# A change to a kernel

A Trainium2 kernel in Tile for eight cores. Each change is traced through the code before it is run; then its result is given, and at the end why.

## The inputs

From the reference program:

~~~python
D_MODEL = 2048
BATCH = 1
SEQ = 256
DEPTH = 1
D_SSM = 1024
SSM_GROUP = 16
N_SSM_GROUPS = D_SSM // SSM_GROUP
SSM_STATE = 64
DT_MIN = 1e-3
DT_MAX = 1e-1
N_HEADS = 8
HEAD_DIM = 128
D_ATT = N_HEADS * HEAD_DIM
Q_BLOCK = 128
N_BRANCHES = 2
D_IN_PROJ = D_SSM + 3 * D_ATT + N_BRANCHES * D_MODEL
N_EXPERT_GROUPS = 4
EXPERTS_PER_GROUP = 8
N_EXPERTS = N_EXPERT_GROUPS * EXPERTS_PER_GROUP
TOP_K_IN_GROUP = 2
D_FF_EXPERT = 512
EPS = 1e-6
kernel_name = "hybrid_s5_stickbreaking_hmoe_block"
~~~

The reference program's inputs, by name, type and shape, before any split over the cores:

~~~text
x: bfloat16 [1, 256, 2048]
attn_norm_g: bfloat16 [1, 2048]
w_in: bfloat16 [1, 2048, 8192]
lambda_re: bfloat16 [1, 64, 64]
lambda_im: bfloat16 [1, 64, 64]
log_dt: bfloat16 [1, 64]
ssm_b_re: bfloat16 [1, 64, 64, 16]
ssm_b_im: bfloat16 [1, 64, 64, 16]
ssm_c_re: bfloat16 [1, 64, 16, 64]
ssm_c_im: bfloat16 [1, 64, 16, 64]
ssm_d: bfloat16 [1, 1024]
w_glu: bfloat16 [1, 1024, 1024]
q_norm_g: bfloat16 [1, 128]
k_norm_g: bfloat16 [1, 128]
w_branch_ssm: bfloat16 [1, 1024, 2048]
w_branch_att: bfloat16 [1, 1024, 2048]
w_out: bfloat16 [1, 2048, 2048]
ffn_norm_g: bfloat16 [1, 2048]
router_group_w: bfloat16 [1, 2048, 4]
router_group_b: bfloat16 [1, 4]
router_expert_w: bfloat16 [1, 2048, 32]
router_expert_b: bfloat16 [1, 32]
expert_w_gate: bfloat16 [1, 32, 2048, 512]
expert_w_up: bfloat16 [1, 32, 2048, 512]
expert_w_down: bfloat16 [1, 32, 512, 2048]
~~~

## The kernel

This version passes the check below.

~~~python
from concourse import mybir
import concourse.bass as bass
from concourse.kernels.custom_comms.mesh import tile_mesh_allgather_device, tile_mesh_alltoall_device
ACT = mybir.ActivationFunctionType
ALU = mybir.AluOpType
AX = mybir.AxisListType
f32, bf, f16 = mybir.dt.float32, mybir.dt.bfloat16, mybir.dt.float16
u32 = mybir.dt.uint32
G8 = [list(range(8))]
C8 = ("core_a", "core_b", "hbm")
EPS = 1e-6
MAGIC = 12582912.0
TWO_PI = 6.283185
LIM = 64
DEPTH = 4
def input_shard_spec():
    return {
        "lambda_re": (None, C8, None), "lambda_im": (None, C8, None), "log_dt": (None, C8),
        "ssm_b_re": (None, C8, None, None), "ssm_b_im": (None, C8, None, None),
        "ssm_c_re": (None, C8, None, None), "ssm_c_im": (None, C8, None, None),
        "ssm_d": (None, C8), "w_glu": (None, None, C8),
        "w_branch_ssm": (None, None, C8), "w_branch_att": (None, None, C8), "w_out": (None, None, C8),
        "router_group_w": (None, C8, None), "router_expert_w": (None, C8, None),
        "expert_w_gate": (None, C8, None, None), "expert_w_up": (None, C8, None, None),
        "expert_w_down": (None, C8, None, None),
    }
def kernel(tc, ins, outs):
    with tc.manual_schedule():
        body(tc, ins, outs)
def body(tc, ins, outs):
    nc = tc.nc
    V, S, T, P, Q = nc.vector, nc.scalar, nc.tensor, nc.gpsimd, nc.sync
    out = outs[0]
    ROW = COL = lambda j: {}
    SYNC = mybir.DependencyInfo(mybir.DependencyClass.Sync, mybir.DependencyReason.DATA)
    def allgather(dst, src, pat, stream):
        tile_mesh_allgather_device(tc, dst, src, pat, replica_groups=G8, stream=stream)
    cst = tc.alloc_tile_pool(name="cst", bufs=1)
    psum = tc.alloc_tile_pool(name="ps", bufs=1, space=bass.MemoryType.PSUM)
    def bank(k, name, shape=(128, 512), dt=f32):
        return psum.tile(list(shape), dt, name=name, tag=f"b{k}")
    def tile(name, shape, dt_=f32, tag=None, bufs=None):
        kw = {} if bufs is None else {"bufs": bufs}
        return cst.tile(list(shape), dt_, name=name, tag=tag or name, **kw)
    def tt(o, a, b, op, eng=None):
        (eng or V).tensor_tensor(out=o, in0=a, in1=b, op=op)
    dmy = tile("dmy", [128, 512], bf)
    V.memset(dmy[:], 0.0)
    def warm(n, bk, after=None, name="w"):
        pw = bank(bk, f"warm{name}")
        for _ in range(n):
            i = T.matmul(pw[:], lhsT=dmy[:, 0:128], rhs=dmy[:], start=True, stop=True)
            if after is not None:
                tc.add_manual_dep(i.ins, after.ins.name, SYNC, reason="warm")
    warm(9, 6, name="0")
    flight = []
    def big(**kw):
        i = Q.dma_start(**kw)
        if len(flight) >= DEPTH:
            tc.add_manual_dep(i.ins, flight[-DEPTH].ins.name, SYNC, reason="depth")
        flight.append(i)
        return i
    def small(name, shape, src, eng=P):
        b = tile(name + "_b", shape, bf)
        eng.dma_start(out=b[:], in_=src)
        return b
    S.preload_act_table_set("natural_log_exp_and_others")
    io = tile("io", [128, 256])
    P.iota(io[:], pattern=[[1, 256]], base=0, channel_multiplier=0, allow_small_or_imprecise_dtypes=True)
    ip = tile("ip", [128, 1])
    P.iota(ip[:], pattern=[[0, 1]], base=0, channel_multiplier=1, allow_small_or_imprecise_dtypes=True)
    lrb = small("lr", [128, 4], ins["lambda_re"][0].rearrange("(j g) p -> (g p) j", g=2), eng=S)
    lib = small("li", [128, 4], ins["lambda_im"][0].rearrange("(j g) p -> (g p) j", g=2), eng=S)
    ldt_b = tile("ldt_b", [128, 4], bf)
    for g in range(2):
        P.dma_start(out=ldt_b[64 * g:64 * g + 64, :],
                    in_=ins["log_dt"][0].rearrange("(j g) -> g j", g=2)[g].partition_broadcast(64))
    xt = [tile(f"x{t}", [128, 2048], bf, f"xa{t}") for t in range(2)]
    for h in range(2):
        for t in range(2):
            Q.dma_start(out=xt[t][:, 1024 * h:1024 * h + 1024], in_=ins["x"][0, 128 * t:128 * t + 128, 1024 * h:1024 * h + 1024])
    g1b = small("g1", [16, 128], ins["attn_norm_g"][0].rearrange("(j p) -> j p", p=128), eng=S)
    cre = small("cre", [128, 64], ins["ssm_c_re"][0].rearrange("g h p -> (g h) p"))
    cim = small("cim", [128, 64], ins["ssm_c_im"][0].rearrange("g h p -> (g h) p"))
    bre = small("bre", [128, 4, 16], ins["ssm_b_re"][0].rearrange("(j g) p h -> (g p) j h", g=2))
    bim = small("bim", [128, 4, 16], ins["ssm_b_im"][0].rearrange("(j g) p h -> (g p) j h", g=2))
    pid = nc.sync.partition_id()
    w_in = ins["w_in"][0]
    def load_win(name, base, w, tag=None):
        tl = tile(name, [128, 16, w], bf, tag)
        for h in range(2):
            src = w_in[1024 * h:1024 * h + 1024, bass.ds(pid * w + base, w)]
            big(out=tl[:, 8 * h:8 * h + 8, :], in_=src.rearrange("(j p) c -> p j c", p=128))
        return tl
    wu = load_win("wu", 0, 128)
    wq = load_win("wq", 1024, 128)
    wk = load_win("wk", 2048, 128)
    wv = load_win("wv", 3072, 128)
    def rowload(name, src, kt, w, step, tag=None):
        tl = tile(name, [128, kt, w], bf, tag)
        s_ = src.rearrange("(j p) c -> p j c", p=128)
        for h in range(0, kt, step):
            big(out=tl[:, h:h + step, :], in_=s_[:, h:h + step, :])
        return tl
    gqb = small("gq", [128, 1], ins["q_norm_g"][0].unsqueeze(1), eng=Q)
    gkb = small("gk", [128, 1], ins["k_norm_g"][0].unsqueeze(1), eng=Q)
    dskb = small("dsk", [128, 1], ins["ssm_d"][0].unsqueeze(1), eng=Q)
    wga = load_win("wga", 6144, 256)
    wgs = load_win("wgs", 4096, 256)
    rwb, rbb = tile("rwb", [128, 2, 36], bf), tile("rbb", [128, 36], bf)
    xo = tile("xo", [128, 2, 256], bf)
    Q.dma_start(out=xo[:], in_=ins["x"][0][:, bass.ds(pid * 256, 256)].rearrange("(t p) c -> p t c", p=128))
    g2b = small("g2", [16, 128], ins["ffn_norm_g"][0].rearrange("(j p) -> j p", p=128), eng=Q)
    g2o_b = small("g2o", [128, 2], ins["ffn_norm_g"][0, bass.ds(pid * 256, 256)].rearrange("(j p) -> p j", p=128), eng=Q)
    Q.dma_start(out=rwb[:, :, 0:4], in_=ins["router_group_w"][0].rearrange("(j p) c -> p j c", p=128))
    Q.dma_start(out=rwb[:, :, 4:36], in_=ins["router_expert_w"][0].rearrange("(j p) c -> p j c", p=128))
    Q.dma_start(out=rbb[:, 0:4], in_=ins["router_group_b"][0].partition_broadcast(128))
    Q.dma_start(out=rbb[:, 4:36], in_=ins["router_expert_b"][0].partition_broadcast(128))
    wglu = rowload("wglu", ins["w_glu"][0], 8, 128, 8)
    wba = rowload("wba", ins["w_branch_att"][0], 8, 256, 4)
    wbs = rowload("wbs", ins["w_branch_ssm"][0], 8, 256, 4)
    wo = rowload("wo", ins["w_out"][0], 16, 256, 4)
    GU = ("expert_w_gate", "expert_w_up")
    def load_gu(e, tags):
        per = 32 // len(tags)
        got = []
        for n, tg_ in enumerate(tags):
            c, k0 = divmod(n * per, 16)
            tl = tile(f"gu{e}_{n}", [128, per, 512], bf, tg_)
            src = ins[GU[c]][0, e].rearrange("(j p) c -> p j c", p=128)
            for h in range(0, per, 2):
                big(out=tl[:, h:h + 2, :], in_=src[:, k0 + h:k0 + h + 2, :])
            got.append(tl)
        return lambda c, kt: got[(c * 16 + kt) // per][:, (c * 16 + kt) % per, :]
    gu = [load_gu(0, [f"E0{n}" for n in range(8)])]
    idf = tile("idf", [128, 128])
    V.tensor_scalar(out=idf[:], in0=io[:, 0:128], scalar1=ip[:], scalar2=None, op0=ALU.is_equal)
    idb = tile("idb", [128, 128], bf)
    V.tensor_copy(out=idb[:], in_=idf[:])
    hpi = tile("hpi", [128, 1])
    V.memset(hpi[:], 1.5707963)
    pm2, gi = tile("pm2", [128, 2]), tile("gi", [128, 8])
    P.tensor_scalar(out=gi[:], in0=io[:, 0:8], scalar1=16.0, scalar2=ip[:], op0=ALU.mult, op1=ALU.subtract)
    P.tensor_scalar(out=gi[:], in0=gi[:], scalar1=0.0, scalar2=None, op0=ALU.is_le)
    alt = tile("alt", [128, 4, 2])
    P.memset(alt[:, :, 0:1], 1.0)
    P.memset(alt[:, :, 1:2], -1.0)
    tt(gi[:], gi[:], alt[:].rearrange("p a b -> p (a b)"), ALU.mult, P)
    sm2 = tile("sm2", [128, 2])
    P.tensor_scalar(out=sm2[:, 1:2], in0=ip[:], scalar1=64.0, scalar2=None, op0=ALU.is_ge)
    P.tensor_scalar(out=sm2[:, 0:1], in0=ip[:], scalar1=64.0, scalar2=None, op0=ALU.is_lt)
    onesf = tile("onesf", [128, 128])
    P.memset(onesf[:], 1.0)
    def t4(name):
        return tile(name, [128, 4])
    lr, li, dt, a0, mag, fr, frt = (t4(n) for n in ("lr", "li", "dt", "a0", "mag", "fr", "frt"))
    V.tensor_copy(out=lr[:], in_=lrb[:])
    V.tensor_copy(out=li[:], in_=lib[:])
    S.activation(out=dt[:], in_=ldt_b[:], func=ACT.Exp)
    tt(a0[:], lr[:], dt[:], ALU.mult)
    S.activation(out=mag[:], in_=a0[:], func=ACT.Exp)
    V.scalar_tensor_tensor(out=fr[:], in0=li[:], scalar=1.0 / 6.283185307179586, in1=dt[:], op0=ALU.mult, op1=ALU.mult)
    def wrap(dst, src, tmp):
        V.tensor_scalar(out=tmp, in0=src, scalar1=MAGIC, scalar2=None, op0=ALU.add)
        V.tensor_scalar(out=tmp, in0=tmp, scalar1=MAGIC, scalar2=None, op0=ALU.subtract)
        V.tensor_tensor(out=dst, in0=src, in1=tmp, op=ALU.subtract)
    wrap(fr[:], fr[:], frt[:])
    sc1 = tile("sc1", [128, 2, 4])
    den, t1, t2, cr, ci, ar, ai = (t4(n) for n in ("den", "t1", "t2", "cr", "ci", "ar", "ai"))
    fa = t4("fa")
    S.activation(out=fa[:], in_=fr[:], func=ACT.Abs)
    S.activation(out=sc1[:, 0, :], in_=fr[:], func=ACT.Sin, scale=TWO_PI)
    S.activation(out=sc1[:, 1, :], in_=fa[:], func=ACT.Sin, scale=-TWO_PI, bias=hpi[:])
    ssq, rstd = tile("ssq", [128, 2]), tile("rstd", [128, 2])
    sqj = tile("sqj", [128, 2048], bf, "zGt")
    sqk = tile("sqk", [128, 2048], bf, "E17")
    S.activation(out=sqj[:], in_=xt[1][:], func=ACT.Square, accum_out=ssq[:, 1:2])
    V.scalar_tensor_tensor(out=sqk[:], in0=xt[0][:], scalar=1.0, in1=xt[0][:], op0=ALU.mult, op1=ALU.mult,
                           accum_out=ssq[:, 0:1])
    V.tensor_reduce(out=pm2[:, 0:1], in_=gi[:], axis=AX.X, op=ALU.add)
    tt(t1[:], lr[:], lr[:], ALU.mult, P)
    tt(t2[:], li[:], li[:], ALU.mult, P)
    tt(den[:], t1[:], t2[:], ALU.add, P)
    V.reciprocal(out=den[:], in_=den[:])
    tt(ar[:], mag[:], sc1[:, 1, :], ALU.mult, P)
    P.tensor_scalar(out=ar[:], in0=ar[:], scalar1=1.0, scalar2=None, op0=ALU.subtract)
    tt(ai[:], mag[:], sc1[:, 0, :], ALU.mult, P)
    tt(t1[:], ar[:], lr[:], ALU.mult, P)
    tt(t2[:], ai[:], li[:], ALU.mult, P)
    tt(cr[:], t1[:], t2[:], ALU.add, P)
    tt(cr[:], cr[:], den[:], ALU.mult, P)
    tt(t1[:], ai[:], lr[:], ALU.mult, P)
    tt(t2[:], ar[:], li[:], ALU.mult, P)
    tt(ci[:], t1[:], t2[:], ALU.subtract, P)
    tt(ci[:], ci[:], den[:], ALU.mult, P)
    P.tensor_scalar(out=pm2[:, 1:2], in0=pm2[:, 0:1], scalar1=-1.0, scalar2=1.0, op0=ALU.mult, op1=ALU.add)
    ph, pht = tile("ph", [128, 4, 256]), tile("pht", [128, 4, 256])
    SN, CS = tile("SN", [128, 4, 256]), tile("CS", [128, 4, 256])
    def sincos(h):
        r = slice(2 * h, 2 * h + 2)
        S.activation(out=SN[:, r], in_=ph[:, r], func=ACT.Sin, scale=TWO_PI)
        S.activation(out=pht[:, r], in_=ph[:, r], func=ACT.Abs)
        S.activation(out=CS[:, r], in_=pht[:, r], func=ACT.Sin, scale=-TWO_PI, bias=hpi[:])
    BT, CT = tile("BT", [128, 2, 128]), tile("CT", [128, 3, 128], bf)
    bb1, bb2 = tile("bb1", [128, 4, 16]), tile("bb2", [128, 4, 16])
    cblk = tile("cblk", [128, 2, 2, 64], bf)
    for n, c_ in enumerate((cre, cim)):
        for g in range(2):
            P.tensor_scalar(out=cblk[:, n, g, :], in0=c_[:], scalar1=pm2[:, g:g + 1], scalar2=None, op0=ALU.mult)
    bblk = tile("bblk", [128, 2, 4, 2, 16])
    for n, (x1, y1, x2, y2, op) in enumerate(((bre, cr, bim, ci, ALU.subtract), (bim, cr, bre, ci, ALU.add))):
        tt(bb1[:], x1[:], y1[:].unsqueeze(2).to_broadcast([128, 4, 16]), ALU.mult, P)
        tt(bb2[:], x2[:], y2[:].unsqueeze(2).to_broadcast([128, 4, 16]), ALU.mult, P)
        tt(bb1[:], bb1[:], bb2[:], op, P)
        for g in range(2):
            P.tensor_scalar(out=bblk[:, n, :, g, :], in0=bb1[:], scalar1=sm2[:, g:g + 1], scalar2=None, op0=ALU.mult)
    def flip_b():
        pt = bank(7, "flipb", (128, 2, 128))
        for n in range(2):
            T.transpose(pt[:, n, :], bblk[:, n].rearrange("p j g h -> p (j g h)"), idf[:])
        S.copy(out=BT[:], in_=pt[:])
    def flip_c():
        pt = bank(6, "flipc", (128, 2, 128), bf)
        for n in range(2):
            T.transpose(pt[:, n, :], cblk[:, n].rearrange("p g c -> p (g c)"), idb[:])
        S.copy(out=CT[:, 0, :], in_=pt[:, 0, :])
        S.mul(out=CT[:, 1:3, :], in_=pt[:], mul=-1.0)
    CrP, CrM, CiM = (CT[:, i, :] for i in range(3))
    g1 = tile("g1", [128, 16])
    pg1 = bank(7, "pg1", (128, 16), bf)
    hT = tile("hT", [128, 16, 256], f16, "hx0")
    hL = tile("hL", [128, 16, 256], bf, "hx1")
    pxt = []
    for b in range(4):
        pt = bank(b, f"xtr{b}", (128, 4, 256), bf)
        pxt.append(pt)
        for k in range(4):
            kt = 4 * b + k
            for t in range(2):
                T.transpose(pt[:, k, 128 * t:128 * t + 128], xt[t][:, 128 * kt:128 * kt + 128], idb[:])
        if b == 0:
            T.transpose(pg1[:], g1b[:], idb[0:16, 0:16])
            V.tensor_copy(out=g1[:], in_=pg1[:])
    def ht(kt, on_v):
        src = pxt[kt // 4][:, kt % 4, :]
        if on_v:
            V.tensor_scalar(out=hT[:, kt, :], in0=src, scalar1=g1[:, kt:kt + 1], scalar2=None, op0=ALU.mult)
        else:
            S.activation(out=hT[:, kt, :], in_=src, func=ACT.Copy, scale=g1[:, kt:kt + 1])
    def hl(kt, eng=None):
        if eng is P:
            hm = tile(f"hm{kt}", [128, 256], f32, ("tga", "tgs")[kt % 2])
            S.activation(out=hm[:], in_=pxt[kt // 4][:, kt % 4, :], func=ACT.Copy, scale=g1[:, kt:kt + 1])
            tt(hL[:, kt, :], hm[:], hT[:, kt, :], ALU.subtract, P)
            return
        V.scalar_tensor_tensor(out=hL[:, kt, :], in0=pxt[kt // 4][:, kt % 4, :], scalar=g1[:, kt:kt + 1],
                                        in1=hT[:, kt, :], op0=ALU.mult, op1=ALU.subtract)
    def inv_rms(dst, src, n):
        V.tensor_scalar(out=dst, in0=src, scalar1=1.0 / n, scalar2=EPS, op0=ALU.mult, op1=ALU.add)
        S.activation(out=dst, in_=dst, func=ACT.Ln)
        S.activation(out=dst, in_=dst, func=ACT.Exp, scale=-0.5)
    S.preload_act_table_set("natural_log_exp_and_others")
    inv_rms(rstd[:], ssq[:], 2048.0)
    for kt in range(16):
        ht(kt, kt // 4 != 2)
    pu = bank(4, "pu", (128, 256))
    for kt in range(16):
        T.matmul(pu[:], lhsT=wu[:, kt, :], rhs=hT[:, kt, :], start=kt == 0, stop=kt == 15)
    flip_c()
    warm(3, 5, name="u")
    diag = tile("diag", [128, 2, 128], f32, "yT")
    for t in range(2):
        V.tensor_scalar(out=diag[:, t, :], in0=idf[:], scalar1=rstd[:, t:t + 1], scalar2=None, op0=ALU.mult)
    for j in range(4):
        V.tensor_scalar(out=ph[:, j, :], in0=io[:], scalar1=fr[:, j:j + 1], scalar2=None, op0=ALU.mult)
    V.tensor_scalar(out=pht[:], in0=ph[:], scalar1=MAGIC, scalar2=None, op0=ALU.add)
    V.tensor_scalar(out=pht[:], in0=pht[:], scalar1=MAGIC, scalar2=None, op0=ALU.subtract)
    tt(ph[:], ph[:], pht[:], ALU.subtract)
    flip_b()
    pb = bank(5, "rbp", (128, 256))
    T.matmul(pb[:], lhsT=onesf[:], rhs=diag[:].rearrange("p t c -> p (t c)"), start=True, stop=True)
    RB = tile("RB", [128, 256])
    S.copy(out=RB[:], in_=pb[:])
    uT = tile("uT", [128, 256])
    tt(uT[:], pu[:], RB[:], ALU.mult)
    sincos(0)
    sincos(1)
    hms = (3, 7, 11)
    for kt in range(16):
        if kt not in hms:
            hl(kt)
    def later_consts():
        lo_tri = tile("lo_tri", [128, 128], bf)
        P.tensor_scalar(out=lo_tri[:], in0=io[:, 0:128], scalar1=ip[:], scalar2=None, op0=ALU.is_lt)
        onesb = tile("onesb", [128, 128], bf)
        P.memset(onesb[:], 1.0)
        mask = tile("mask", [128, 384])
        P.memset(mask[:, 128:256], 1.0)
        for c0 in (0, 256):
            P.tensor_scalar(out=mask[:, c0:c0 + 128], in0=io[:, 0:128], scalar1=ip[:], scalar2=None, op0=ALU.is_gt)
        return lo_tri, onesb, mask
    lo_tri, onesb, mask = later_consts()
    for kt in hms:
        hl(kt, P)
    py = bank(5, "py", (128, 256))
    pbus, sw = {}, {}
    def ssm_bu(j):
        pbus[j] = bank((6, 7, 0, 1)[j], f"pbu{j}", (128, 2, 256))
        r = slice(32 * j, 32 * j + 32)
        for c in range(2):
            T.matmul(pbus[j][:, c, :], lhsT=BT[r, c, :], rhs=uT[r, :], start=True, stop=True, **ROW(j))
    def ssm_scan(j):
        m1 = tile(f"m1_{j}", [128, 2, 256], f32, "m1", 2)
        m2 = tile(f"m2_{j}", [128, 2, 256], f32, "m2", 2)
        csb = CS[:, j:j + 1, :].to_broadcast([128, 2, 256])
        snb = SN[:, j:j + 1, :].to_broadcast([128, 2, 256])
        pbu = pbus[j]
        tt(m1[:], pbu[:], csb, ALU.mult)
        tt(m2[:], pbu[:], snb, ALU.mult)
        tt(m1[:, 0, :], m1[:, 0, :], m2[:, 1, :], ALU.add)
        tt(m1[:, 1, :], m1[:, 1, :], m2[:, 0, :], ALU.subtract)
        for c in range(2):
            V.tensor_tensor_scan(out=m2[:, c, :], data0=mag[:, j:j + 1].to_broadcast([128, 256]), data1=m1[:, c, :],
                                 initial=0.0, op0=ALU.mult, op1=ALU.add)
        p1 = tile(f"p1_{j}", [128, 2, 256], f16, "p1", 2)
        p2 = tile(f"p2_{j}", [128, 2, 256], f16, "p2", 2)
        tt(p1[:], m2[:], csb, ALU.mult, P)
        tt(p2[:], m2[:], snb, ALU.mult, V if j == 3 else P)
        sw[j] = (p1, p2)
    def ssm_out(j):
        p1, p2 = sw[j]
        for n, (l, r) in enumerate(((CrP, p1[:, 0, :]), (CiM, p1[:, 1, :]), (CrM, p2[:, 1, :]), (CiM, p2[:, 0, :]))):
            T.matmul(py[32 * j:32 * j + 32, :], lhsT=l[:, 32 * j:32 * j + 32], rhs=r, start=n == 0, stop=n == 3, **COL(j))
    tot, ssk = tile("tot", [128, 4]), tile("ssk", [128, 4])
    pqs = [None, None]
    def proj(t, i, lo):
        if i == 0 and not lo:
            pqs[t] = bank((4, 2)[t], f"pq{t}", (128, 3, 128))
        w, h = (wq, wk, wv)[i], (hT, hL)[lo]
        for kt in range(16):
            T.matmul(pqs[t][:, i, :], lhsT=h[:, kt, 128 * t:128 * t + 128], rhs=w[:, kt, :],
                     start=(i == 0 and kt == 0 and not lo), stop=(i == 2 and kt == 15 and lo == 1))
    pgs = {}
    def gate(nm, w, bk, i):
        if i == 0:
            pgs[nm] = bank(bk, f"pg{nm}", (128, 2, 256))
        for kt in range(16):
            T.matmul(pgs[nm][:, i, :], lhsT=w[:, kt, 128 * i:128 * i + 128], rhs=hT[:, kt, :], start=kt == 0, stop=kt == 15)
    ssm_bu(0)
    ssm_bu(1)
    gu.append(load_gu(1, ("pht", "wu") + tuple(f"E1{n}" for n in range(2, 8))))
    for t in range(2):
        for i in range(3):
            proj(t, i, 0)
    ssm_bu(2)
    ssm_bu(3)
    ssm_scan(0)
    for i in range(3):
        proj(0, i, 1)
    ssm_scan(1)
    ssm_out(0)
    for i in range(3):
        proj(1, i, 1)
    ssm_scan(2)
    gate("a", wga, 6, 0)
    ssm_out(1)
    gate("a", wga, 6, 1)
    ssm_scan(3)
    def f4(name, src, eng=P):
        t_ = tile(name, src.shape)
        eng.tensor_copy(out=t_[:], in_=src[:])
        return t_
    dsk, gq, gk = f4("dsk", dskb), f4("gq", gqb), f4("gk", gkb)
    P.tensor_scalar(out=gq[:], in0=gq[:], scalar1=128.0 ** -0.5, scalar2=None, op0=ALU.mult)
    vt = tile("vt", [128, 2, 2, 128], f16)
    sc3 = tile("sc3", [128, 128], f32, "sc3")
    for t in range(2):
        for i in range(2):
            S.activation(out=sc3[:], in_=pqs[t][:, i, :], func=ACT.Square, scale=rstd[:, t:t + 1],
                         accum_out=ssk[:, 2 * t + i:2 * t + i + 1])
        S.activation(out=vt[:, t, 0, :], in_=pqs[t][:, 2, :], func=ACT.Copy, scale=rstd[:, t:t + 1])
    inv_rms(tot[:], ssk[:], 128.0)
    for t in range(2):
        V.tensor_scalar(out=tot[:, 2 * t:2 * t + 2], in0=tot[:, 2 * t:2 * t + 2], scalar1=rstd[:, t:t + 1],
                        scalar2=None, op0=ALU.mult)
    ssm_out(2)
    qkT = []
    for i, g in ((0, gq), (1, gk)):
        pt = bank((0, 1)[i], f"qkt{i}", (128, 256))
        for t in range(2):
            qn = tile(f"qn{i}{t}", [128, 128], f32, "qn", 2)
            S.activation(out=qn[:], in_=pqs[t][:, i, :], func=ACT.Copy, scale=tot[:, 2 * t + i:2 * t + i + 1])
            T.transpose(pt[:, 128 * t:128 * t + 128], qn[:], idf[:])
        hi_ = tile(f"qh{i}", [128, 256], f16)
        lo_ = tile(f"ql{i}", [128, 256], bf)
        S.activation(out=hi_[:], in_=pt[:], func=ACT.Copy, scale=g[:])
        V.scalar_tensor_tensor(out=lo_[:], in0=pt[:], scalar=g[:], in1=hi_[:], op0=ALU.mult, op1=ALU.subtract)
        qkT.append((hi_, lo_))
    (qh, ql), (kh, kl) = qkT
    ssm_out(3)
    zG = tile("zG", [128, 8, 256], f16, "zGt")
    yaG = tile("yaG", [128, 8, 256], f16, "ph")
    ysG = tile("ysG", [128, 8, 256], f16, "xa1")
    c1 = tc.collective(replica_groups=G8, shared_outs=[zG[:], yaG[:], ysG[:]], sems=3, stream="z")
    cc = c1.__enter__()
    z_sem, ya_sem, ys_sem = cc.sems
    yT, zf, zh = tile("yT", [128, 256], f32, "yT"), tile("zf", [128, 256]), tile("zh", [128, 256], f16)
    V.scalar_tensor_tensor(out=yT[:], in0=uT[:], scalar=dsk[:], in1=py[:], op0=ALU.mult, op1=ALU.add)
    S.activation(out=zf[:], in_=yT[:], func=ACT.Gelu_apprx_tanh)
    V.tensor_copy(out=zh[:], in_=zf[:])
    cc.remote_dma_broadcast_einops(zG[:], zh[:], remote_sem=z_sem, repeat="R p f -> S p R f")
    pz = bank(3, "pz", (128, 384))
    for kb, (c0, q0) in enumerate(((0, 0), (256, 128))):
        nq = 256 - q0
        for n, (l, r) in enumerate(((kh, qh), (kh, ql), (kl, qh))):
            T.matmul(pz[:, c0:c0 + nq], lhsT=l[:, 128 * kb:128 * kb + 128], rhs=r[:, q0:256], start=n == 0, stop=n == 2)
    ab, ln = tile("ab", [128, 384]), tile("ln", [128, 384])
    S.activation(out=ab[:], in_=pz[:], func=ACT.Abs)
    S.activation(out=ab[:], in_=ab[:], func=ACT.Exp, scale=-1.0)
    S.activation(out=ln[:], in_=ab[:], func=ACT.Ln, bias=1.0)
    gate("s", wgs, 7, 0)
    sp, lw = tile("sp", [128, 384]), tile("lw", [128, 384])
    V.scalar_tensor_tensor(out=sp[:], in0=pz[:], scalar=0.0, in1=ln[:], op0=ALU.max, op1=ALU.add)
    sph, spl = tile("sph", [128, 384], bf), tile("spl", [128, 384], bf)
    spm = tile("spm", [128, 384], f32, "ab")
    tt(spm[:], sp[:], mask[:], ALU.mult)
    V.tensor_copy(out=sph[:], in_=spm[:])
    tt(spl[:], spm[:], sph[:], ALU.subtract)
    V.scalar_tensor_tensor(out=lw[:], in0=pz[:], scalar=0.0, in1=ln[:], op0=ALU.min, op1=ALU.subtract)
    for t in range(2):
        V.scalar_tensor_tensor(out=vt[:, t, 1, :], in0=pqs[t][:, 2, :], scalar=rstd[:, t:t + 1], in1=vt[:, t, 0, :],
                               op0=ALU.mult, op1=ALU.subtract)
    ptl = bank(0, "ptl", (128, 384))
    for n, s_ in enumerate((sph, spl)):
        T.matmul(ptl[:, 0:256], lhsT=lo_tri[:], rhs=s_[:, 0:256], start=n == 0, stop=False)
    for n, s_ in enumerate((sph, spl)):
        T.matmul(ptl[:, 128:256], lhsT=onesb[:], rhs=s_[:, 256:384], start=False, stop=n == 1)
    for n, s_ in enumerate((sph, spl)):
        T.matmul(ptl[:, 256:384], lhsT=lo_tri[:], rhs=s_[:, 256:384], start=n == 0, stop=n == 1)
    gate("s", wgs, 7, 1)
    tt(lw[:], lw[:], ptl[:], ALU.subtract)
    we = tile("we", [128, 384], f32, "ln")
    S.activation(out=we[:], in_=lw[:], func=ACT.Exp)
    wT = tile("wT", [128, 384], f16)
    tt(wT[:], we[:], mask[:], ALU.mult)
    pa = bank(1, "pa", (128, 256))
    for n in range(2):
        T.matmul(pa[:], lhsT=vt[:, 0, n, :], rhs=wT[:, 0:256], start=n == 0, stop=False)
    for n in range(2):
        T.matmul(pa[:, 128:256], lhsT=vt[:, 1, n, :], rhs=wT[:, 256:384], start=False, stop=n == 1)
    cc.wait_inc(z_sem, 16, acquire=[zG[:]])
    pgl = bank(5, "pgl", (128, 256))
    for kt in range(8):
        T.matmul(pgl[:], lhsT=wglu[:, kt, :], rhs=zG[:, kt, :], start=kt == 0, stop=kt == 7)
    yah = tile("yah", [128, 256], f16)
    V.tensor_copy(out=yah[:], in_=pa[:])
    cc.remote_dma_broadcast_einops(yaG[:], yah[:], remote_sem=ya_sem, repeat="R p f -> S p R f")
    th = tile("th", [128, 256], f32, "uT")
    S.activation(out=th[:], in_=pgl[:], func=ACT.Tanh, scale=0.5)
    ysh = tile("ysh", [128, 256], f16)
    V.scalar_tensor_tensor(out=ysh[:], in0=th[:], scalar=1.0, in1=zf[:], op0=ALU.add, op1=ALU.mult)
    cc.remote_dma_broadcast_einops(ysG[:], ysh[:], remote_sem=ys_sem, repeat="R p f -> S p R f")
    cc.wait_inc(ya_sem, 16, acquire=[yaG[:]])
    cc.wait_inc(ys_sem, 16, acquire=[ysG[:]])
    c1.__exit__(None, None, None)
    tg = {}
    for nm in "as":
        t_ = tile(f"tg{nm}", [128, 2, 256])
        tt(t_[:], pgs[nm][:], RB[:].unsqueeze(1).to_broadcast([128, 2, 256]), ALU.mult)
        S.activation(out=t_[:], in_=t_[:], func=ACT.Tanh, scale=0.5)
        tg[nm] = t_
    pvp = nc.gpsimd.partition_id()
    up_tri = tile("up_tri", [128, 128], bf)
    P.tensor_scalar(out=up_tri[:], in0=io[:, 0:128], scalar1=ip[:], scalar2=None, op0=ALU.is_gt)
    rio, ow = tile("rio", [128, 4]), tile("ow", [128, 4])
    P.tensor_scalar(out=rio[:], in0=io[:, 0:4], scalar1=-1.0, scalar2=8.0, op0=ALU.mult, op1=ALU.add)
    P.tensor_copy(out=ow[:], in_=io[:, bass.ds(pvp * 4, 4)])
    rbf = f4("rbf", rbb)
    g2o = f4("g2o", g2o_b)
    rwg = tile("rwg", [128, 2, 36])
    for i in range(2):
        P.tensor_scalar(out=rwg[:, i, :], in0=rwb[:, i, :], scalar1=g2o[:, i:i + 1], scalar2=None, op0=ALU.mult)
    rwH, rwL = tile("rwH", [128, 2, 36], f16), tile("rwL", [128, 2, 36], bf)
    P.tensor_copy(out=rwH[:], in_=rwg[:])
    tt(rwL[:], rwg[:], rwH[:], ALU.subtract, P)
    idh = tile("idh", [128, 128], f16)
    P.tensor_copy(out=idh[:], in_=idf[:])
    pxo = bank(0, "pxo", (128, 2, 256), bf)
    for i in range(2):
        for t in range(2):
            T.transpose(pxo[:, i, 128 * t:128 * t + 128], xo[:, t, 128 * i:128 * i + 128], idb[:])
    pg2 = bank(5, "pg2", (128, 16), bf)
    T.transpose(pg2[:], g2b[:], idb[0:16, 0:16])
    g2 = tile("g2", [128, 16])
    V.tensor_copy(out=g2[:], in_=pg2[:])
    xoT = tile("xoT", [128, 2, 256])
    S.copy(out=xoT[:], in_=pxo[:])
    mG = tile("mG", [128, 8, 512], f16, "hx0")
    c2 = tc.collective(replica_groups=G8, shared_outs=[mG[:]], sems=2, stream="m")
    cc = c2.__enter__()
    m_sems = cc.sems
    ma, ms = tile("ma", [128, 2, 256], f32, "m1", 2), tile("ms", [128, 2, 256], f32, "m2", 2)
    mh = tile("mh", [128, 2, 256], f16, "yT")
    pbr = {"s": bank(2, "pbrs", (128, 2, 256)), "a": bank(4, "pbra", (128, 2, 256))}
    for nm, w, gG in (("a", wba, yaG), ("s", wbs, ysG)):
        for i in range(2):
            for kt in range(8):
                T.matmul(pbr[nm][:, i, :], lhsT=w[:, kt, 128 * i:128 * i + 128], rhs=gG[:, kt, :], start=kt == 0, stop=kt == 7)
    V.scalar_tensor_tensor(out=ma[:], in0=tg["a"][:], scalar=1.0, in1=pbr["a"][:], op0=ALU.add, op1=ALU.mult)
    for i in range(2):
        V.scalar_tensor_tensor(out=ms[:, i, :], in0=tg["s"][:, i, :], scalar=1.0, in1=pbr["s"][:, i, :], op0=ALU.add, op1=ALU.mult)
        mhc = V.scalar_tensor_tensor(out=mh[:, i, :], in0=ms[:, i, :], scalar=0.5, in1=ma[:, i, :], op0=ALU.mult, op1=ALU.add)
        if i == 0:
            warm(10, 5, after=mhc, name="m")
        cc.remote_dma_broadcast_einops(mG[:, :, 256 * i:256 * i + 256], mh[:, i, :], remote_sem=m_sems[i], repeat="R p f -> S p R f")
    for i in range(2):
        cc.wait_inc(m_sems[i], 16, acquire=[mG[:, :, 256 * i:256 * i + 256]])
    c2.__exit__(None, None, None)
    po = bank(3, "po", (128, 2, 256))
    for h in range(2):
        for i in range(2):
            for r in range(8):
                T.matmul(po[:, i, :], lhsT=wo[:, 2 * r + h, 128 * i:128 * i + 128], rhs=mG[:, r, 256 * h:256 * h + 256],
                         start=(h == 0 and i == 0 and r == 0), stop=(h == 1 and i == 1 and r == 7))
    x1T = tile("x1T", [128, 2, 256], f32, "m2", 2)
    x1s = tile("x1s", [128, 2, 256], bf, "m1", 2)
    xH, xL = tile("xH", [128, 2, 256], f16, "p1", 2), tile("xL", [128, 2, 256], bf, "p2", 2)
    pl = bank(0, "pl", (128, 2, 64))
    px1 = bank(1, "px1", (128, 2, 256), f16)
    for i in range(2):
        V.scalar_tensor_tensor(out=x1T[:, i, :], in0=po[:, i, :], scalar=0.5, in1=xoT[:, i, :], op0=ALU.mult, op1=ALU.add)
        S.copy(out=xH[:, i, :], in_=x1T[:, i, :])
    for i in range(2):
        tt(xL[:, i, :], x1T[:, i, :], xH[:, i, :], ALU.subtract)
        S.activation(out=x1s[:, i, :], in_=x1T[:, i, :], func=ACT.Square)
    n = 0
    for x_, w_ in ((xH, rwH), (xH, rwL), (xL, rwH)):
        for t in range(2):
            for i in range(2):
                T.matmul(pl[:, t, 0:36], lhsT=x_[:, i, 128 * t:128 * t + 128], rhs=w_[:, i, :], start=n == 0, stop=False)
                n += 1
    for t in range(2):
        for i in range(2):
            T.matmul(pl[:, t, 36:37], lhsT=x1s[:, i, 128 * t:128 * t + 128], rhs=onesb[:, 0:1], start=False,
                     stop=(t == 1 and i == 1))
    lg = tile("lg", [128, 2, 37])
    lgc = V.tensor_copy(out=lg[:], in_=pl[:, :, 0:37])
    lgG = tile("lgG", [128, 8, 74], f32, "tgs")
    X1 = tile("X1", [128, 8, 512], f16, "wo")
    c3 = tc.collective(replica_groups=G8, shared_outs=[lgG[:], X1[:]], sems=2, stream="lg")
    cc = c3.__enter__()
    lg_sem, x1_sem = cc.sems
    cc.remote_dma_broadcast_einops(lgG[:], lg[:].rearrange("p t c -> p (t c)"), remote_sem=lg_sem, repeat="R p f -> S p R f")
    for t in range(2):
        for i in range(2):
            T.transpose(px1[:, t, 128 * i:128 * i + 128], xH[:, i, 128 * t:128 * t + 128], idh[:])
    warm(13, 5, after=lgc, name="1")
    x1h = tile("x1h", [128, 2, 256], f16, "RB")
    S.copy(out=x1h[:], in_=px1[:])
    S.preload_act_table_set("natural_log_exp_and_others")
    cc.remote_dma_broadcast_einops(X1[:], x1h[:].rearrange("p t c -> p (t c)"), remote_sem=x1_sem, repeat="R p f -> S p R f")
    cc.wait_inc(lg_sem, 16, acquire=[lgG[:]])
    cc.wait_inc(x1_sem, 16, acquire=[X1[:]])
    c3.__exit__(None, None, None)
    gu.append(load_gu(2, ("xa0", "wq", "wk", "wv", "SN", "CS", "zGt", "xa1")))
    gu.append(load_gu(3, ("hx1", "wgs", "wga", "hx0")))
    rt = tile
    ls = rt("ls", [128, 2, 37])
    V.tensor_reduce(out=ls[:].rearrange("p t c -> p (t c)"), in_=lgG[:].rearrange("p r f -> p f r"), axis=AX.X, op=ALU.add)
    r2 = rt("r2", [128, 2])
    inv_rms(r2[:], ls[:, :, 36], 2048.0)
    L = rt("L", [128, 2, 36])
    for t in range(2):
        Lc = V.scalar_tensor_tensor(out=L[:, t, :], in0=ls[:, t, 0:36], scalar=r2[:, t:t + 1], in1=rbf[:], op0=ALU.mult, op1=ALU.add)
    warm(3, 5, after=Lc, name="3")
    gl = L[:, :, 0:4]
    gmx = rt("gmx", [128, 2])
    V.tensor_reduce(out=gmx[:], in_=gl, axis=AX.X, op=ALU.max)
    gd = rt("gd", [128, 2, 4])
    tt(gd[:], gl, gmx[:].unsqueeze(2).to_broadcast([128, 2, 4]), ALU.subtract)
    gn = rt("gn", [128, 2, 4])
    S.activation(out=gn[:], in_=gd[:], func=ACT.Exp)
    pri = rt("pri", [128, 2, 4])
    V.scalar_tensor_tensor(out=pri[:], in0=gd[:], scalar=0.0, in1=rio[:].unsqueeze(1).to_broadcast([128, 2, 4]),
                           op0=ALU.is_ge, op1=ALU.mult)
    pmx = rt("pmx", [128, 2])
    V.tensor_reduce(out=pmx[:], in_=pri[:], axis=AX.X, op=ALU.max)
    tt(pri[:], pri[:], pmx[:].unsqueeze(2).to_broadcast([128, 2, 4]), ALU.subtract)
    EL = rt("EL", [128, 2, 4, 8])
    V.scalar_tensor_tensor(out=EL[:], in0=pri[:].unsqueeze(3).to_broadcast([128, 2, 4, 8]), scalar=1e30,
                           in1=L[:, :, 4:36].rearrange("p t (g e) -> p t g e", g=4), op0=ALU.mult, op1=ALU.add)
    mx = rt("mx", [128, 2, 8])
    mi = rt("mi", [128, 2, 8], u32)
    mif = rt("mif", [128, 2, 2])
    for t in range(2):
        V.max(out=mx[:, t, :], in_=EL[:, t].rearrange("p g e -> p (g e)"))
    for t in range(2):
        V.max_index(out=mi[:, t, :], in_max=mx[:, t, :], in_values=EL[:, t].rearrange("p g e -> p (g e)"))
    elc = V.tensor_copy(out=mif[:], in_=mi[:, :, 0:2])
    o1 = rt("o1", [128, 2, 4])
    o2 = rt("o2", [128, 2, 4])
    owb = ow[:].unsqueeze(1).to_broadcast([128, 2, 4])
    tt(o1[:], owb, mif[:, :, 0:1].to_broadcast([128, 2, 4]), ALU.is_equal)
    tt(o2[:], owb, mif[:, :, 1:2].to_broadcast([128, 2, 4]), ALU.is_equal)
    selb = rt("selb", [128, 2, 4], bf)
    tt(selb[:], o1[:], o2[:], ALU.add)
    md, gtop, e1, e2 = (rt(n, [128, 2]) for n in ("md", "gtop", "e1", "e2"))
    tt(md[:], mx[:, :, 1], mx[:, :, 0], ALU.subtract)
    S.activation(out=e2[:], in_=md[:], func=ACT.Exp)
    V.tensor_reduce(out=gtop[:], in_=gn[:], axis=AX.X, op=ALU.add)
    pp = bank(6, "pp", (128, 2, 4))
    T.matmul(pp[:, 0, :], lhsT=up_tri[:], rhs=selb[:, 0, :], start=True, stop=True)
    T.matmul(pp[:, 1, :], lhsT=onesb[:], rhs=selb[:, 0, :], start=True, stop=False)
    T.matmul(pp[:, 1, :], lhsT=up_tri[:], rhs=selb[:, 1, :], start=False, stop=True)
    pm = rt("pm", [128, 2, 4])
    pmc = V.scalar_tensor_tensor(out=pm[:], in0=pp[:], scalar=1.0, in1=selb[:], op0=ALU.add, op1=ALU.mult)
    warm(3, 5, after=pmc, name="4")
    Sg = rt("Sg", [128, 2, 256], f16, "ab")
    Sc = rt("Sc", [128, 2, 256], bf, "ln")
    So = rt("So", [128, 2, 256], bf, "sp")
    for t in range(2):
        v4 = lambda a: a[:, t, :].rearrange("p (e c) -> p e c", e=4)
        tt(v4(So), io[:, 1:65].unsqueeze(1).to_broadcast([128, 4, 64]), pm[:, t, :].unsqueeze(2).to_broadcast([128, 4, 64]), ALU.is_equal)
        V.tensor_scalar(out=Sg[:, t, :], in0=So[:, t, :], scalar1=r2[:, t:t + 1], scalar2=None, op0=ALU.mult)
    XTs = [cst.tile([128, 4, 256], bf, name=f"XT{n}", tag=tg_, bufs=b_)
           for n, (tg_, b_) in enumerate((("m1", 2), ("m2", 2), ("tga", 1), ("ph", 1)))]
    XT = lambda kt: XTs[kt // 4][:, kt % 4, :]
    for kp in range(8):
        pg = bank((0, 1, 2, 3, 4, 7)[kp % 6], f"pga{kp}", (128, 2, 256))
        for i in range(2):
            for t in range(2):
                T.matmul(pg[:, i, :], lhsT=X1[:, kp, 256 * t + 128 * i:256 * t + 128 * i + 128], rhs=Sg[:, t, :],
                         start=t == 0, stop=t == 1)
        for i in range(2):
            kt = 2 * kp + i
            if kp % 2 == 0:
                S.activation(out=XT(kt), in_=pg[:, i, :], func=ACT.Copy, scale=g2[:, kt:kt + 1])
            else:
                V.tensor_scalar(out=XT(kt), in0=pg[:, i, :], scalar1=g2[:, kt:kt + 1], scalar2=None, op0=ALU.mult)
    V.scalar_tensor_tensor(out=e1[:], in0=e2[:], scalar=1.0, in1=gtop[:], op0=ALU.add, op1=ALU.mult)
    V.reciprocal(out=e1[:], in_=e1[:])
    tt(e2[:], e2[:], e1[:], ALU.mult)
    cw = rt("cw", [128, 2, 4])
    for t in range(2):
        v4 = lambda a: a[:, t, :].rearrange("p (e c) -> p e c", e=4)
        V.tensor_scalar(out=cw[:, t, :], in0=o1[:, t, :], scalar1=e1[:, t:t + 1], scalar2=None, op0=ALU.mult)
        V.scalar_tensor_tensor(out=cw[:, t, :], in0=o2[:, t, :], scalar=e2[:, t:t + 1], in1=cw[:, t, :], op0=ALU.mult, op1=ALU.add)
        tt(v4(Sc), v4(So), cw[:, t, :].unsqueeze(2).to_broadcast([128, 4, 64]), ALU.mult)
    hot = rt("hot", [128, 2, 2, 32], bf)
    tt(hot[:], io[:, 0:32].unsqueeze(1).unsqueeze(1).to_broadcast([128, 2, 2, 32]),
       mif[:].unsqueeze(3).to_broadcast([128, 2, 2, 32]), ALU.is_equal)
    most, most_i = rt("most", [128, 1]), rt("most_i", [128, 1], mybir.dt.int32)
    def combine():
        PT = cst.tile([128, 2, 256], bf, name="PT", tag="lw")
        ppt = bank(6, "ppt", (128, 2, 256), bf)
        for pr in range(2):
            for t in range(2):
                T.transpose(ppt[:, pr, 128 * t:128 * t + 128], Sc[:, t, 128 * pr:128 * pr + 128], idb[:])
        V.tensor_copy(out=PT[:], in_=ppt[:])
        pc = bank(7, "pcount", (128, 32))
        for t in range(2):
            for k in range(2):
                T.matmul(pc[:], lhsT=onesb[:], rhs=hot[:, t, k, :], start=t + k == 0, stop=t + k == 2)
        V.tensor_reduce(out=most[:], in_=pc[:], axis=AX.X, op=ALU.max)
        V.tensor_copy(out=most_i[:], in_=most[:])
        return PT
    hid = []
    for e in range(4):
        ph_ = bank(e, f"ph{e}", (128, 4, 2, 64))
        for ft in range(4):
            for c in range(2):
                for kt in range(16):
                    T.matmul(ph_[:, ft, c, :], lhsT=gu[e](c, kt)[:, 128 * ft:128 * ft + 128], rhs=XT(kt)[:, 64 * e:64 * e + 64],
                             start=kt == 0, stop=kt == 15)
        sg = cst.tile([128, 4, 64], f32, name="sg", tag="mask")
        S.activation(out=sg[:], in_=ph_[:, :, 0, :], func=ACT.Silu)
        hd = cst.tile([128, 4, 64], bf, name=f"hid{e}", tag=("qh0", "ql0", "qh1", "ql1")[e])
        tt(hd[:], sg[:], ph_[:, :, 1, :], ALU.mult)
        hid.append(hd)
        if e == 1:
            PT = combine()
    DT = (("E00", "E01", "wba", "wbs"), ("E02", "E03", "E04", "E05"), ("E06", "E07", "pht", "wu"), ("E12", "E13", "E14", "E15"))
    wdc = []
    for dc in range(4):
        got = []
        for e in range(4):
            tl = cst.tile([128, 4, 512], bf, name=f"wd{dc}{e}", tag=DT[dc][e])[:]
            src = ins["expert_w_down"][0, e].rearrange("(j p) c -> p j c", p=128)[:, :, 512 * dc:512 * dc + 512]
            for h in range(0, 4, 2):
                big(out=tl[:, h:h + 2, :], in_=src[:, h:h + 2, :])
            got.append(tl)
        wdc.append(got)
    pvp = nc.gpsimd.partition_id()
    xow = cst.tile([128, 4, 2, 64], f32, name="xow", tag="tgs")
    xf = X1[:].rearrange("p r f -> p (r f)")
    for dc in range(4):
        for t in range(2):
            P.tensor_copy(out=xow[:, dc, t, :], in_=xf[:, bass.ds((pvp // 4) * 512 + (pvp % 4) * 64 + (1024 * dc + 256 * t), 64)])
    TA, TB = ("E16", "E17", "xa0", "xa1"), ("zGt", "wq", "wk", "wv")
    tAs = [cst.tile([128, 2048], bf, name=f"tA{dc}", tag=TA[dc]) for dc in range(4)]
    tBs = [cst.tile([128, 2048], bf, name=f"tB{dc}", tag=TB[dc]) for dc in range(4)]
    rvs = [t_[:, 0:1024].rearrange("p (a b) -> p a b", a=8) for t_ in tBs]
    fins = [t_[:, 1024:2048].rearrange("p (t r f) -> p t r f", t=2, r=8) for t_ in tBs]
    c4 = tc.collective(replica_groups=G8, shared_outs=[*rvs, *fins], sems=8, stream="out")
    cc = c4.__enter__()
    def down(dc):
        oc = tAs[dc][:, 0:1024].rearrange("p (a b) -> p a b", a=2)
        for pr in range(2):
            pd = bank(4 + pr, f"pd{dc}{pr}")
            for ft in range(4):
                for ee in range(2):
                    e = 2 * pr + ee
                    T.matmul(pd[64 * ee:64 * ee + 64, :], lhsT=hid[e][:, ft, :], rhs=wdc[dc][e][:, ft, :],
                             start=ft == 0, stop=ft == 3)
            if pr == 0:
                S.copy(out=oc[:, pr, :], in_=pd[:])
            else:
                V.tensor_copy(out=oc[:, pr, :], in_=pd[:])
    def scatter(dc):
        oc = tAs[dc][:, 0:1024].rearrange("p (a b) -> p a b", a=2)
        part = tAs[dc][:, 1024:2048].rearrange("p (a b) -> p a b", a=8)
        for t in range(2):
            psc = bank(6 + t, f"psc{dc}{t}")
            for pr in range(2):
                T.matmul(psc[:], lhsT=PT[:, pr, 128 * t:128 * t + 128], rhs=oc[:, pr, :], start=pr == 0, stop=pr == 1)
            o_ = part[:, :, 64 * t:64 * t + 64]
            i_ = psc[:].rearrange("p (s f) -> p s f", s=8)
            if t == 0:
                S.copy(out=o_, in_=i_)
            else:
                V.tensor_copy(out=o_, in_=i_)
        cc.remote_dma_broadcast_einops(rvs[dc], part, remote_sem=cc.sems[2 * dc], rearrange="R P S F -> S P R F")
    def collect(dc):
        cc.wait_inc(cc.sems[2 * dc], 16, acquire=[rvs[dc]])
        psm = bank(dc, f"psm{dc}", (128, 128))
        for r in range(8):
            T.matmul(psm[:], lhsT=idb[:], rhs=rvs[dc][:, r, :], start=r == 0, stop=r == 7)
        yo = cst.tile([128, 2, 64], bf, name=f"yo{dc}", tag="yo", bufs=2)
        tt(yo[:].rearrange("p t f -> p (t f)"), psm[:], xow[:, dc].rearrange("p t f -> p (t f)"), ALU.add)
        cc.remote_dma_broadcast_einops(fins[dc], yo[:], remote_sem=cc.sems[2 * dc + 1], repeat="R p t f -> S p t R f")
    def store(dc):
        cc.wait_inc(cc.sems[2 * dc + 1], 16, acquire=[fins[dc]])
        Q.dma_start(out=out[0][:, 512 * dc:512 * dc + 512].rearrange("(t p) c -> p t c", p=128),
                    in_=fins[dc].rearrange("p t r f -> p t (r f)"))
    for dc in range(3):
        down(dc)
        scatter(dc)
    for dc in range(3):
        collect(dc)
    down(3)
    scatter(3)
    for dc in range(3):
        store(dc)
    collect(3)
    store(3)
    c4.__exit__(None, None, None)
    full = nc.values_load(most_i[0:1, 0:1], min_val=0, max_val=256)
    with tc.If(full > LIM):
        pmo = rt("pmo", [128, 2, 4])
        V.tensor_scalar(out=pmo[:], in0=pm[:], scalar1=float(LIM), scalar2=None, op0=ALU.subtract)
        PX = cst.tile([128, 4, 2, 256], bf, name="PX", tag="ph")
        hidx = []
        for e in range(4):
            sgx = cst.tile([128, 2, 192], f16, name=f"sgx{e}", tag="tga")
            scx = cst.tile([128, 2, 256], bf, name=f"scx{e}", tag="m2", bufs=2)
            V.memset(scx[:], 0.0)
            for t in range(2):
                V.tensor_scalar(out=sgx[:, t, :], in0=io[:, 1:193], scalar1=pmo[:, t, e:e + 1], scalar2=r2[:, t:t + 1],
                                op0=ALU.is_equal, op1=ALU.mult)
                V.tensor_scalar(out=scx[:, t, 0:192], in0=io[:, 1:193], scalar1=pmo[:, t, e:e + 1], scalar2=cw[:, t, e:e + 1],
                                op0=ALU.is_equal, op1=ALU.mult)
            px = bank(6, f"pxx{e}", (128, 2, 256), bf)
            for st in range(2):
                for t in range(2):
                    T.transpose(px[:, st, 128 * t:128 * t + 128], scx[:, t, 128 * st:128 * st + 128], idb[:])
            V.tensor_copy(out=PX[:, e], in_=px[:])
            xg = cst.tile([128, 16, 192], bf, name=f"xg{e}", tag="hx1")
            for kt in range(16):
                pg = bank(kt % 4, f"pgx{e}_{kt}", (128, 192))
                for t in range(2):
                    T.matmul(pg[:], lhsT=X1[:, kt // 2, 256 * t + 128 * (kt % 2):256 * t + 128 * (kt % 2) + 128], rhs=sgx[:, t, :],
                             start=t == 0, stop=t == 1)
                V.tensor_scalar(out=xg[:, kt, :], in0=pg[:], scalar1=g2[:, kt:kt + 1], scalar2=None, op0=ALU.mult)
            w = load_gu(e, [f"E0{n}" for n in range(8)])
            hx = cst.tile([128, 4, 192], bf, name=f"hidx{e}", tag=("ab", "ln", "sp", "mask")[e])
            for ft in range(4):
                ph_ = bank(4 + ft % 2, f"phx{e}{ft}", (128, 2, 192))
                for c in range(2):
                    for kt in range(16):
                        T.matmul(ph_[:, c, :], lhsT=w(c, kt)[:, 128 * ft:128 * ft + 128], rhs=xg[:, kt, :], start=kt == 0, stop=kt == 15)
                sx = cst.tile([128, 192], f32, name=f"sx{e}{ft}", tag="m1", bufs=2)
                S.activation(out=sx[:], in_=ph_[:, 0, :], func=ACT.Silu)
                tt(hx[:, ft, :], sx[:], ph_[:, 1, :], ALU.mult)
            hidx.append(hx)
        tAx = [cst.tile([128, 1024], bf, name=f"tAx{dc}", tag=TA[dc]) for dc in range(4)]
        tBx = [cst.tile([128, 2048], bf, name=f"tBx{n}", tag=g_) for n, g_ in enumerate(("SN", "CS", "wba", "wbs"))]
        rvx = [t_[:, c:c + 1024].rearrange("p (a b) -> p a b", a=8) for t_ in tBx[0:2] for c in (0, 1024)]
        fnx = [t_[:, c:c + 1024].rearrange("p (t r f) -> p t r f", t=2, r=8) for t_ in tBx[2:4] for c in (0, 1024)]
        cx = tc.collective(replica_groups=G8, shared_outs=[*rvx, *fnx], sems=8, stream="out")
        cc = cx.__enter__()
        for dc in range(4):
            yx = cst.tile([128, 4, 2, 512], bf, name=f"yx{dc}", tag="wgs")
            for e in range(4):
                wx = cst.tile([128, 4, 512], bf, name=f"wdx{dc}{e}", tag=("E12", "E13", "E14", "E15")[e])
                big(out=wx[:], in_=ins["expert_w_down"][0, e].rearrange("(j p) c -> p j c", p=128)[:, :, 512 * dc:512 * dc + 512])
                for st, m in ((0, 128), (1, 64)):
                    pd = bank(st, f"pdx{dc}{e}{st}")
                    for ft in range(4):
                        T.matmul(pd[0:m, :], lhsT=hidx[e][:, ft, 128 * st:128 * st + m], rhs=wx[:, ft, :], start=ft == 0, stop=ft == 3)
                    V.tensor_copy(out=yx[0:m, e, st, :], in_=pd[0:m, :])
            part = tAx[dc][:].rearrange("p (a b) -> p a b", a=8)
            for t in range(2):
                psc = bank(6 + t, f"pscx{dc}{t}")
                for e in range(4):
                    for st, m in ((0, 128), (1, 64)):
                        T.matmul(psc[:], lhsT=PX[0:m, e, st, 128 * t:128 * t + 128], rhs=yx[0:m, e, st, :],
                                 start=e + st == 0, stop=e + st == 4)
                V.tensor_copy(out=part[:, :, 64 * t:64 * t + 64], in_=psc[:].rearrange("p (s f) -> p s f", s=8))
            cc.remote_dma_broadcast_einops(rvx[dc], part, remote_sem=cc.sems[2 * dc], rearrange="R P S F -> S P R F")
            cc.wait_inc(cc.sems[2 * dc], 16, acquire=[rvx[dc]])
            psm = bank(2 + dc % 2, f"psmx{dc}", (128, 128))
            for n, rv in enumerate((rvs[dc], rvx[dc])):
                for r in range(8):
                    T.matmul(psm[:], lhsT=idb[:], rhs=rv[:, r, :], start=n + r == 0, stop=n + r == 8)
            yo = cst.tile([128, 2, 64], bf, name=f"yox{dc}", tag="yo", bufs=2)
            tt(yo[:].rearrange("p t f -> p (t f)"), psm[:], xow[:, dc].rearrange("p t f -> p (t f)"), ALU.add)
            cc.remote_dma_broadcast_einops(fnx[dc], yo[:], remote_sem=cc.sems[2 * dc + 1], repeat="R p t f -> S p t R f")
            cc.wait_inc(cc.sems[2 * dc + 1], 16, acquire=[fnx[dc]])
            Q.dma_start(out=out[0][:, 512 * dc:512 * dc + 512].rearrange("(t p) c -> p t c", p=128),
                        in_=fnx[dc].rearrange("p t r f -> p t (r f)"))
        cx.__exit__(None, None, None)
    psum.release()
    cst.release()
~~~

## The check

Each version is built for the chip and then run in the instruction-level simulator with its race detector on. The run must end, and the outputs must be finite and agree with the reference within bounds. A version can fail by a data race, a semaphore race, a deadlock, NaN or inf, wrong values, a read of memory that it has not written, or a refusal by the build. The simulator fills memory that was never written with NaN and refuses most reads of bytes that still belong to an earlier tile. Tile gives a tile its slot at its first write; tiles of one tag take their slots in the order in which the code first writes them, while other ready work may be reordered; a deadlock over slots is found when the kernel is built. The race detector takes semaphore waits and drains, with what follows from them, as order. Queue order serves between TensorE's matmuls and transposes, except in the row-tile case below; on another engine it does not order a compute instruction's write after an earlier compute instruction's read, whatever the distance. It also counts as data races, when nothing orders them, two engines on one PSUM bank and 32-partition quadrant, reads included; two matmuls from different row tiles of one tiling mode into one bank and quadrant; and two Pool instructions in which different Q7 cores both read or both write the same 16 partitions, the cores being counted from each operand's start partition. A wait on an engine's compute instruction covers its earlier compute instructions. Most reads of SBUF or PSUM bytes last written under another tensor's name are refused, padding included.

## Change 1, to the kernel above

~~~diff
--- before.py
+++ after.py
@@ -703,7 +703,7 @@
     fins = [t_[:, 1024:2048].rearrange("p (t r f) -> p t r f", t=2, r=8) for t_ in tBs]
     c4 = tc.collective(replica_groups=G8, shared_outs=[*rvs, *fins], sems=8, stream="out")
     cc = c4.__enter__()
-    def down(dc):
+    def down(dc, between=None):
         oc = tAs[dc][:, 0:1024].rearrange("p (a b) -> p a b", a=2)
         for pr in range(2):
             pd = bank(4 + pr, f"pd{dc}{pr}")
@@ -713,18 +713,21 @@
                     T.matmul(pd[64 * ee:64 * ee + 64, :], lhsT=hid[e][:, ft, :], rhs=wdc[dc][e][:, ft, :],
                              start=ft == 0, stop=ft == 3)
             if pr == 0:
+                V.tensor_copy(out=oc[:, pr, :], in_=pd[:])
+                if between is not None:
+                    between()
+            else:
                 S.copy(out=oc[:, pr, :], in_=pd[:])
-            else:
-                V.tensor_copy(out=oc[:, pr, :], in_=pd[:])
     def scatter(dc):
         oc = tAs[dc][:, 0:1024].rearrange("p (a b) -> p a b", a=2)
         part = tAs[dc][:, 1024:2048].rearrange("p (a b) -> p a b", a=8)
+        pscs = [bank(6 + t, f"psc{dc}{t}") for t in range(2)]
+        for pr in range(2):
+            for t in (1, 0):
+                T.matmul(pscs[t][:], lhsT=PT[:, pr, 128 * t:128 * t + 128], rhs=oc[:, pr, :], start=pr == 0, stop=pr == 1)
         for t in range(2):
-            psc = bank(6 + t, f"psc{dc}{t}")
-            for pr in range(2):
-                T.matmul(psc[:], lhsT=PT[:, pr, 128 * t:128 * t + 128], rhs=oc[:, pr, :], start=pr == 0, stop=pr == 1)
             o_ = part[:, :, 64 * t:64 * t + 64]
-            i_ = psc[:].rearrange("p (s f) -> p s f", s=8)
+            i_ = pscs[t][:].rearrange("p (s f) -> p s f", s=8)
             if t == 0:
                 S.copy(out=o_, in_=i_)
             else:
@@ -735,7 +738,7 @@
         psm = bank(dc, f"psm{dc}", (128, 128))
         for r in range(8):
             T.matmul(psm[:], lhsT=idb[:], rhs=rvs[dc][:, r, :], start=r == 0, stop=r == 7)
-        yo = cst.tile([128, 2, 64], bf, name=f"yo{dc}", tag="yo", bufs=2)
+        yo = cst.tile([128, 2, 64], bf, name=f"yo{dc}", tag="yo", bufs=4)
         tt(yo[:].rearrange("p t f -> p (t f)"), psm[:], xow[:, dc].rearrange("p t f -> p (t f)"), ALU.add)
         cc.remote_dma_broadcast_einops(fins[dc], yo[:], remote_sem=cc.sems[2 * dc + 1], repeat="R p t f -> S p t R f")
     def store(dc):
@@ -745,9 +748,7 @@
     for dc in range(3):
         down(dc)
         scatter(dc)
-    for dc in range(3):
-        collect(dc)
-    down(3)
+    down(3, lambda: [collect(dc) for dc in range(3)])
     scatter(3)
     for dc in range(3):
         store(dc)
~~~

### Trace

1. Hunks in order.
(a) `down(dc, between=None)`: new callback argument.
(b) In `down`, the `pr == 0` copy of bank 4 moves from ScalarE to VectorE, and the `pr == 1` copy of bank 5 moves the other way. `between()` runs after the first copy.
(c) In `scatter`, both `psc` tiles (banks 6 and 7) are made first, and the matmuls run pr outer, t in (1, 0).
(d) `yo` in `collect` takes `bufs=4` instead of 2, tag "yo", 256 B per partition per slot.
(e) The three collects run inside `down(3)`, between its halves.

2. Do the swapped copies still cover all of `oc`? `oc` is `[128, 2, 512]` bf16 in `tAs[dc][:, 0:1024]`. VectorE writes `oc[:, 0, :]` and ScalarE writes `oc[:, 1, :]`, 1024 B each, disjoint. Source `pd` is `[128, 512]` f32, one whole bank. The Trainium skill's PSUM page allows both engines to read PSUM, and the destinations are in SBUF, so the 4-byte rule on PSUM writes is not touched. Both operands are legal, and each half is written once.

3. Bank ownership under the swap. At dc=0, TensorE fills bank 4 with 8 matmuls (4 ft × 2 ee), VectorE reads it, TensorE fills bank 5, and ScalarE reads it. At dc=1, `pd10` takes tag b4 again with one slot, so its first write needs the release of `pd00`, whose last accessor is now the VectorE copy. That wait is between different engines and is generated from the recorded accesses; the same applies to bank 5 with ScalarE. While TensorE writes bank 5, VectorE reads bank 4: these are different banks, and the skill's collision rule is by bank and quadrant. No pair shares a bank unsynchronised.

4. Column tiles in `pd`: `pd[64 * ee:64 * ee + 64, :]` puts the groups of ee=0 and ee=1 in partitions 0–63 and 64–127, hence in different quadrants. Each group's `start` at ft=0 clears only its own quadrants. These lines are unchanged.

5. Matmul order in `scatter`. For one dc: (pr0,t1) start into bank 7, (pr0,t0) start into bank 6, (pr1,t1) stop into bank 7, (pr1,t0) stop into bank 6. Could the second `start` wipe the first group? The skill's zero region is the one bank that holds the output. Bank 7's bits survive the start in bank 6, so each group adds its pr=1 term to its pr=0 term. The operands match the old ones: `PT[:, pr, 128 * t:128 * t + 128]` is K=128, M=128, and `oc[:, pr, :]` is N=512. The sums are the same.

6. Slots for `pscs`. Both tiles are made before either is written, but their tags are b6 and b7. Within b6 the sequence is `ppt`, psc00, psc10, psc20, psc30; within b7 it is `pcount`, psc01 and so on. The reversed t order swaps first writes between tags only, never inside one. psc10's first matmul needs the ScalarE copy of psc00, and psc11's needs the VectorE copy of psc01; both belong to the previous trip and depend on nothing later. No cycle arises.

7. Evacuation. `i_` now reads `pscs[t]`: ScalarE reads bank 6 into columns 0–63 of each row of `part`, VectorE reads bank 7 into columns 64–127. The broadcast of `part` follows both. `part` is the upper half of `tAs[dc]`, disjoint from `oc`. All bytes of `part` are written before the send.

8. Python side of the callback. `down(3, lambda: [collect(dc) for dc in range(3)])` calls `collect`, defined by then. The comprehension has its own dc, so `down` keeps dc=3 and the second half still uses `wdc[3]` and `bank(5, "pd31")`. For dc 0–2, `between` is None and skipped.

9. Order on the engines in the last trip. TensorE: eight matmuls into bank 4, psm0, psm1, psm2 (8 matmuls each, banks 0, 1, 2), eight into bank 5, then scatter(3). VectorE: copy of pd30, three adds for yo0–yo2. ScalarE: copy of pd31. Could a core stall for ever at `cc.wait_inc(cc.sems[2 * dc], 16, ...)`? For dc 0–2 the increments come from scatter(0..2), which every core issues before entering `down(3)`. No core's scatter(0..2) depends on a collect. The sends stay in the order part0–2, fin0–2, part3, fin3. Each semaphore keeps a single wait for 16 and a single use, since sems 2·dc and 2·dc+1 are distinct. The counts are undisturbed.

10. Do the collects meet the half-finished `down(3)` in memory? They read `rvs[0..2]` in `tBs`, `xow` and `idb`; they write banks 0–2, `yo` and `fins[0..2]`. `down(3)` holds banks 4 and 5, `tAs[3]`, `hid` and `wdc[3]` (tags E12–E15). There is no overlap. Banks 0–2 last held `ph0`–`ph2`, read by the expert loop, and `hid` is already a dependency of every `down`.

11. First write of `tAs[3]` (tag xa1) now comes from VectorE. Its previous holder is the last tile of `gu[2]`, read by expert 2's matmuls. The release depends on those readers, which finish without any dependency on `tAs`.

12. `yo` slots. yo0, yo1, yo2, yo3 take four slots, so yo2 no longer has to wait for the send of yo0. This lowers waiting and adds 2 × 256 = 512 B per partition. The large tags add to roughly 200 KiB of about 208 KiB usable, so the growth is small against what remains.

13. Tag consistency. The conditional block still says `name=f"yox{dc}", tag="yo", bufs=2`, while the main path says 4. Shapes and dtype match. Does the pool accept two counts for one tag? The printed lines give the same count wherever a tag is reused with one, and no refusal rule is shown. Keeping four, raising to the maximum, or using two would each give legal slots: yox0 needs only the earlier yo sends to be over. If two slots were kept, step 9's order still holds, since yo2 would wait for yo0's send, which has no dependency on later work. The remaining danger is an explicit check in the builder, which the lines neither show nor exclude.

14. Weighing. The riskiest new access is the interleaved accumulation in banks 6 and 7, closed by the zero region being one bank; next is the early wait inside `down(3)`, closed by scatter(0..2) preceding it on all cores. No race, cycle or changed value was found. The mismatch of `bufs` in the conditional block is the one residue and would appear as a build refusal. The version is expected to pass.

Verdict before the run: it passes the check (chance of passing: 87 in 100).

### Result

The version was refused by the build.

~~~text
AssertionError: In a pool, same tags must have the same bufs, align_bytes and offset, but bufs 2 != 4 or align_bytes 32 != 32 or offset None != None for yo
~~~

## Why change 1 failed

Another version passed the same check. Against the failing version:

~~~diff
--- before.py
+++ after.py
@@ -823,7 +823,7 @@
             for n, rv in enumerate((rvs[dc], rvx[dc])):
                 for r in range(8):
                     T.matmul(psm[:], lhsT=idb[:], rhs=rv[:, r, :], start=n + r == 0, stop=n + r == 8)
-            yo = cst.tile([128, 2, 64], bf, name=f"yox{dc}", tag="yo", bufs=2)
+            yo = cst.tile([128, 2, 64], bf, name=f"yox{dc}", tag="yo", bufs=4)
             tt(yo[:].rearrange("p t f -> p (t f)"), psm[:], xow[:, dc].rearrange("p t f -> p (t f)"), ALU.add)
             cc.remote_dma_broadcast_einops(fnx[dc], yo[:], remote_sem=cc.sems[2 * dc + 1], repeat="R p t f -> S p t R f")
             cc.wait_inc(cc.sems[2 * dc + 1], 16, acquire=[fnx[dc]])
~~~

The message names tag `yo`: "same tags must have the same bufs, align_bytes and offset, but bufs 2 != 4". The deciding rule comes from the message: within one pool, every `tile` call on a tag must give the same `bufs`, `align_bytes` and `offset`. Here `align_bytes` (32) and `offset` (None) agree, so `bufs` alone differs.

Two calls on `cst` use the tag. The change made the one in `collect` read `name=f"yo{dc}", tag="yo", bufs=4`. It left the one under `tc.If(full > LIM)` as `name=f"yox{dc}", tag="yo", bufs=2`. The body of the `tc.If`, which has no `Else` here, is traced into the program whatever the runtime value of `full`, so the second declaration is met at every build. The four `collect` calls come first in the code and the `yox` call later, and the assertion stops the build with the two counts set against each other.

In the kernel before the change both calls said `bufs=2`; that agreement protected them.

The repair's single hunk sets `bufs=4` on the `yox` call. It cures the fault: the tag then has one consistent count of four slots. The declaration shape `[128, 2, 64]` and dtype `bf` already matched. The reordering in `down` and `scatter` is untouched by that hunk.

On a chip. The build refuses this version, so no program exists and nothing reaches a chip.

The trace in hindsight. Step 13 reached the place, quoted `name=f"yox{dc}", tag="yo", bufs=2`, and asked the right question. It then set it aside with "no refusal rule is shown", reasoning that a pool that kept four, took the maximum or used two would be legal. It did name "an explicit check in the builder" as the remaining danger, and step 14 kept that as "the one residue" of a possible build refusal. The verdict of a pass rested on the unchecked assumption that the builder tolerates two slot counts on one tag.

The code pointed the other way. Tags `m1`, `m2`, `p1` and `p2` repeat `bufs` 2 at every reuse: `ma` and `ms`, `x1T` and `x1s`, `xH` and `xL`, `sx`, `scx`, and the `XTs` list, which carries `("m1", 2), ("m2", 2), ("tga", 1), ("ph", 1)`. Step 13 saw this agreement and read it as neutral, though such careful repetition suggests a requirement.

Step 12 gave "roughly 200 KiB" without a sum. The added 512 B per partition is right.

Steps 9 and 14 treat `cc.wait_inc` as a place where a core could stall. By default the call executes nothing and holds no engine: this core's later accesses to the buffers in `acquire=` wait for the count. The slip did not affect the outcome.

To carry over. When a change alters `bufs` on one `tile` call, search the same pool for every other call with that tag, arms of `tc.If` included, and require the same count, since the build asserts that tags agree in `bufs`, `align_bytes` and `offset`.
